# A change to a kernel

A Trainium2 kernel in raw Bass. Each change is traced through the code before it is run; then its result is given, and at the end why.

## The inputs

From the reference program:

~~~python
D_MODEL = 1024
BATCH = 1
SEQ = 512
DEPTH = 2
N_MIXERS = 2
N_A_LAYERS = (DEPTH + 1) // 2
N_B_LAYERS = DEPTH // 2
GLA_HEADS = 4
GLA_DK = (D_MODEL // 2) // GLA_HEADS
GLA_DV = D_MODEL // GLA_HEADS
GLA_GATE_RANK = 16
GLA_GATE_NORM = 16.0
GLA_CHUNK = 64
GLA_QK = GLA_HEADS * GLA_DK
GLA_V = GLA_HEADS * GLA_DV
GLA_IN = 2 * GLA_QK + 2 * GLA_V + 2 * GLA_GATE_RANK
DIFF_HEADS = 8
DIFF_DH = D_MODEL // DIFF_HEADS // 2
DIFF_QK = DIFF_HEADS * 2 * DIFF_DH
DIFF_V = DIFF_HEADS * 2 * DIFF_DH
DIFF_IN = 2 * DIFF_QK + DIFF_V
Q_BLOCK = 128
REL_BUCKETS = 32
REL_MAX_DIST = 128
D_FF = 2816
EPS = 1e-6
DEPTH_2 = 1
D_MIX = D_MODEL
D_LRU = D_MIX // 2
D_ATTN = D_MIX - D_LRU
LRU_BLOCKS = 8
LRU_BLOCK_W = D_LRU // LRU_BLOCKS
CONV_W = 4
LRU_C = 8.0
N_HEADS = 8
HEAD_DIM = D_ATTN // N_HEADS
MOBA_BLOCK = 256
MOBA_TOPK = 3
Q_CHUNK = 16
D_IN = 2 * D_LRU + 4 * D_ATTN
_drawn_inputs = setup_inputs
def setup_inputs(seed=0):
    out = dict(first_inputs(seed))
    for name, value in second_inputs(seed + 1).items():
        if name != "x":
            out[name + "_2"] = value
    return out
def setup_inputs(seed=0):
    import zlib
    import numpy as np
    out = dict(_drawn_inputs(seed))
    spreads = {}
    factors = {'gla_o_norm_g': 4.255,
     'diff_qk_norm_g': 4.24,
     'diff_subln_g': 6.512,
     'b_ada_2': 6.687,
     'norm_g_2': 7.795,
     'conv_b_2': 30.914,
     'lru_ba_2': 64.0,
     'lru_bi_2': 64.0,
     'q_norm_g_2': 8.0,
     'k_norm_g_2': 8.0}
    for name, (base, spread) in spreads.items():
        noise = np.random.default_rng([zlib.crc32(name.encode()), seed]).standard_normal(out[name].shape)
        drawn = base * np.exp(spread * noise) if base else spread * noise
        out[name] = __import__('jax').numpy.asarray(drawn.astype(out[name].dtype))
    for name, factor in factors.items():
        out[name] = (out[name] * factor).astype(out[name].dtype)
    return out
~~~

## The kernel

This version passes the check below. Parts that the changes do not touch are left out, as marked.

~~~python
from contextlib import ExitStack
import numpy as np
import concourse.bass as bass
from concourse import mybir
F32 = mybir.dt.float32
F32R = mybir.dt.float32r
I32 = mybir.dt.int32
ALU = mybir.AluOpType
ACT = mybir.ActivationFunctionType
D = 1024
S = 512
KT = D // 128
# ... lines 13 to 16 left out
NSLOT = 4
FF_PARTS = ((0, 12), (12, 10))
LEVELS = (1, 2, 4, 8, 16, 32, 64, 128, 256)
# ... lines 20 to 25 stand in the diff
COLS = {}
_n = 0
for _name, _k in (
    ("norm_g", 48), ("b_gate", 8), ("o_norm_g", 2), ("qk_g", 2), ("lam_vecs", 4), ("subln_g", 1), ("table", 8),
# ... lines 30 to 38 left out
    def wait_ge(self, sem, value):
        if self.seen.get(sem.name, 0) < value:
            self.engine.wait_ge(sem, value)
            self.seen[sem.name] = value
class Weights:
    def __init__(self):
        self.panels, self.units, self.stage = [], [], {}
# ... lines 46 to 54 left out
        for half in (0, 1):
# ... lines 56 to 98 left out
        for half in range(2):
# ... lines 100 to 106 left out
def fill(units):
    n, left = 0, []
    for tag, i, more in units:
        for half in range(2):
            n += 1
            at = [("half", tag, i, half)]
            for w in [w for w in left if w[0] <= n]:
                left.remove(w)
                at.append(("later", w[1], w[2], w[3]))
                if w[3] < w[4]:
                    left.append((n + 1, w[1], w[2], w[3] + 1, w[4]))
            if half and more:
                left.append((n + 1, tag, i, 1, more))
            yield at
    at = []
    while left:
        for w in list(left):
            left.remove(w)
            at.append(("later", w[1], w[2], w[3]))
            if w[3] < w[4]:
                left.append((w[0], w[1], w[2], w[3] + 1, w[4]))
    yield at
def gla_steps():
    steps = [("half", t, 0, half) for t in ("lr", "q", "k") for half in (0, 1)]
    for h in range(4):
        units = [("q", h + 1, 0), ("k", h + 1, 0)] if h < 3 else []
        units += [("v", 2 * h, 1), ("v", 2 * h + 1, 1), ("g", 2 * h, 0), ("g", 2 * h + 1, 0)]
        filler = fill(units)
        for step in range(11):
# ... lines 136 to 138 left out
            if h < 3 or step % 4 != 3 and step < 9:
                steps += next(filler, [])
                if step == 0 and h < 3:
                    steps += next(filler, [])
        steps.append(("head", h, 11))
        for at in filler:
            steps += at
    steps += [("y", n) for n in range(6)]
    steps += [("output", 3, 1), ("begin", 0, 6), ("begin", 1, 6), ("output", 3, 2), ("y", 6), ("y", 7)]
# ... lines 148 to 178 stand in the diff
    def qkv(h):
        return [("q", h, 2), ("k", h, 2), ("v", h, 1)]
    g = [("gate", n, 2) for n in GATES]
    return ([("xl", k, 2) for k in range(4)] + qkv(0) + qkv(1) + g[0:3] + qkv(2) + g[3:4] + qkv(3) + g[4:])
def hybrid_steps():
    filler = fill(hybrid_units())
    steps, piece = [], 0
# ... lines 186 to 190 left out
    behind = []
    for n in range(34):
# ... lines 193 to 196 left out
        behind = []
# ... lines 198 to 218 left out
x_hi x_lo sq sq_first sq_last norm lnb
f_g f_silu f_u f_p f_ah f_al f_x out_x
zero onehot bias_mm bias_rows bias_vec bias_rep
# ... lines 222 to 229 stand in the diff
""".split()
def build(nc, a):
    with ExitStack() as ctx:
        sem = {n: ctx.enter_context(nc.semaphore(n)) for n in SEMS}
        def sb(name, shape, dt=F32, where=ctx):
            return where.enter_context(nc.sbuf_tensor("sb_" + name, shape, dt))
        psum = [ctx.enter_context(nc.psum_tensor(f"ps{i}", [128, 512], F32)) for i in range(8)]
# ... lines 237 to 244 left out
        rb = sb("rb", [128, S])
        lnb = sb("lnb", [128, S])
        sqs = sb("sqs", [128, S])
        sq = sb("sq", [128, S])
        small = sb("small", [128, 96])
        ada = sb("ada", [128, 24])
        ones, ident, blk = cst[:, 0, :], cst[:, 1, :], cst[:, 2, :]
# ... lines 252 to 260 left out
        with ExitStack() as mem:
# ... lines 262 to 276 left out
            GV = [t_(f"v{i}", [128, 4, 256]) for i in range(2)]
# ... lines 278 to 302 left out
        with ExitStack() as mem:
# ... lines 304 to 310 left out
            HV = [t_(f"v{i}", [128, 4, 128]) for i in range(2)]
# ... lines 312 to 319 left out
        XH, XL = tiles_of(xh), tiles_of(xl)
# ... lines 321 to 323 left out
        def col(name, i=0):
            return par[:, COLS[name][0] + i:COLS[name][0] + i + 1]
# ... lines 326 to 340 left out
        NU = len(W.units)
        first_out = {"gla": first["ffn1"] - KT, "diff": first["ffn3"] - KT, "hybrid": NU - KT}
# ... lines 343 to 355 left out
        GS, DS, HS = gla_steps(), diff_steps(), hybrid_steps()
        g_unit = {(s[1], s[2]): n for n, s in enumerate(s for s in GS if s[0] == "half" and s[3] == 0)}
        d_unit = {(s[1], s[2]): n for n, s in enumerate(s for s in DS if s[0] == "half" and s[3] == 0)}
        h_unit = {(s[1], s[2]): n for n, s in enumerate(s for s in HS if s[0] == "half" and s[3] == 0)}
        h_units = list(h_unit)
        n_gate = rank(GATES)
# ... lines 362 to 369 stand in the diff
        def ln_done(key):
            return 2 * n_rsqrt[key] - 1
        def rsqrt_done(key):
            return 2 * n_rsqrt[key]
        sq_done = {}
        for n, adds in enumerate((9, 15, 15, 15, 15, 15, 11)):
            sq_done[n] = sq_done.get(n - 1, 0) + adds
# ... lines 377 to 417 left out
        def act_program(e):
            w = Waits(e)
            table = ["ln_exp"]
            def act(out, in_, func, scale=1.0, bias=0.0, accum=None):
                if func in (ACT.Exp, ACT.Ln):
                    if table[0] != "ln_exp":
                        e.preload_act_table_set("natural_log_exp_and_others")
                    table[0] = "ln_exp"
                elif func in (ACT.Silu, ACT.Sigmoid, ACT.Tanh, ACT.Sqrt):
                    table[0] = func
                if accum is None:
                    return e.activation(out, in_, func, bias=bias, scale=scale)
                return e.activation(out, in_, func, bias=bias, scale=scale, accum_out=accum)
# ... lines 431 to 444 left out
            def rsqrt_into(out, src, n, key):
                w.wait_ge(sem["par"], 16)
                w.wait_ge(sem["lnb"], ln_done(key) - 1)
                act(lnb[:, :], src, ACT.Ln, scale=1.0 / n, bias=col("eps")).then_inc(sem["lnb"], 1)
                w.wait_ge(sem["lnb"], ln_done(key))
                act(out, lnb[:, :], ACT.Exp, scale=-0.5).then_inc(sem["lnb"], 1)
# ... lines 451 to 477 left out
                            w.wait_ge(sem["sq"], sq_done[6])
                            act((sq, rb)[m - KT + 2][:, :], x[:, m, :], ACT.Square).then_inc(sem["sq_last"], 1)
            def project_out(name, begun, n, norm):
                for m in range(KT):
                    u = first_out[name] + m
                    w_hi(u)
                    if m < begun:
                        w_hi(u + 1)
                    if m == KT - 1 and norm is not None:
                        for t in range(KT - 1):
                            w.wait_ge(sem["out_x"], n * KT + t + 1)
                            w.wait_ge(sem["out_k"], n * KT + t + 1)
                            x_hi(norm, t)
                if norm is not None:
                    w.wait_ge(sem["out_x"], n * KT + KT)
                    w.wait_ge(sem["out_k"], n * KT + KT)
                    x_hi(norm, KT - 1)
# ... lines 495 to 552 left out
            def level(h, li):
                n, B = 9 * h + li, LEVELS[li]
                Q, K = eq[n % 2], ek[n % 2]
                def half(arr, which):
                    return arr[:, :].rearrange("p (n two b) -> p n two b", two=2, b=B)[:, :, which, :]
# ... lines 558 to 575 left out
            def scores(h, i, ring):
                B = 0 if i == 0 else LEVELS[i - 1]
                A = at[h % 2]
# ... lines 579 to 590 left out
                else:
                    rows = A[:, 0:2048].rearrange("p (n c) -> p n c", c=512)
                    for g in range(2):
# ... lines 594 to 596 left out
                        act(rows[:, 2 * g:2 * g + 2, (1 - g) * 256:(2 - g) * 256],
                            b[:, :].rearrange("p (n c) -> p n c", c=256), ACT.Copy).then_inc(sem["g_atc"], 1)
            def diff():
                u = first["diff"]
                for s in DS:
                    if s[0] == "half":
                        _, tag, h, half = s
                        w_hi(u + half)
                        u += half
                        if s == ("half", "q", 0, 1):
# ... lines 607 to 639 stand in the diff
                    elif s[0] == "attend":
# ... lines 641 to 648 stand in the diff
                        w.wait_ge(sem["d_turn"], n + 1)
                        if n >= 4:
                            w.wait_ge(sem["d_pv"], n // 4)
# ... lines 652 to 669 stand in the diff
                        used(w, first_out["diff"] - 1)
                        act(xh[:, n, :], O[:, n, :], ACT.Copy).then_inc(sem["d_yhi"], 1)
                    elif s[0] == "begin":
                        w_hi(u)
            def hybrid():
                u = first["hybrid"]
                norm_factor(6, HYB_MISC)
                for m in range(KT):
                    w.wait_ge(sem["h_z"], m + 1)
                    act(xh[:, m, :], (hpb[:2] + hrq)[m % 4][:, :], ACT.Identity,
                        bias=ada[:, m:m + 1]).then_inc(sem["h_hi"], 1)
# ... lines 681 to 757 left out
            def recurrence(piece):
# ... lines 759 to 768 left out
                elif piece == 2:
                    w.wait_ge(sem["h_tanh"], 4)
                    for t in range(4):
                        act(rg[:, t, :], rg[:, t, :], ACT.Exp,
                            scale=small[:, 24 + t:25 + t]).then_inc(sem["h_a"], 1)
# ... lines 774 to 790 left out
            ffn(0)
            gla()
            project_out("gla", 4, 0, 2)
# ... lines 794 to 800 stand in the diff
            act(s_, s_, ACT.Exp, scale=-1.0).then_inc(sem["sp_act"], 1)
            act(small[:, 8:16], cols("c"), ACT.Silu).then_inc(sem["silu_c"], 1)
            ffn(3)
            hybrid()
            project_out("hybrid", 4, 2, None)
        def dve_program(e):
            w = Waits(e)
            made = [0]
            def w_lo(n_used_now):
                while made[0] < min(n_used_now + NSLOT, NU):
# ... lines 811 to 813 left out
                    hi, lo = whi[u % NSLOT][:, 0:nk, :], wlo[u % NSLOT][:, 0:nk, :]
# ... lines 815 to 822 left out
            def ffn(f):
# ... lines 824 to 826 left out
                for part, (k0, n) in enumerate(FF_PARTS):
                    for j in range(n):
# ... lines 829 to 833 left out
                        w.wait_ge(sem["lnb"], rsqrt_done(("norm", NORM_OF_FFN[f])))
# ... lines 835 to 847 left out
                        w.wait_ge(sem["f_p"], J + 1)
                        e.tensor_tensor(al[:, j, :], v[:, :], ah[:, j, :].bitcast(F32),
                                        ALU.subtract).then_inc(sem["f_al"], 1)
                        if f == 1 and part == 0 and j == 3:
                            for k in range(2):
                                w.wait_ge(sem["bias_mm"], k + 1)
                                e.tensor_copy(bias_rows[:, k * 512:(k + 1) * 512],
                                              psum[(FFN_AUX, FFN_NORM)[k]][0:8, :]).then_inc(sem["bias_rows"], 1)
                        if f == 3 and j % 2:
                            ada_pair(pairs)
                            pairs += 1
                    for m in range(KT):
                        w_lo(u)
                        w_lo(u + 1)
# ... lines 862 to 872 left out
            def ada_pair(n):
# ... lines 874 to 878 left out
                if n < 12:
# ... lines 880 to 885 left out
                    for t in range(1, KT):
                        w.wait_ge(sem["ada_col"], KT * n + t)
                        e.scalar_tensor_tensor(out=acc[:, :], in0=rawt[:, t, :], scalar=small[:, 8 + t:9 + t],
                                               in1=acc[:, :], op0=ALU.mult, op1=ALU.add).then_inc(sem["ada_col"], 1)
            def project_out(name, begun, n, norm):
                for m in range(KT):
                    u = first_out[name] + m
                    w_lo(u)
                    if m < begun:
                        w_lo(u + 1)
                    if m == KT - 1 and norm is not None:
                        for t in range(KT - 1):
# ... lines 898 to 904 stand in the diff
                        e.scalar_tensor_tensor(out=x[:, m, :], in0=b, scalar=ada[:, 16 + m:17 + m], in1=x[:, m, :],
                                               op0=ALU.mult, op1=ALU.add).then_inc(sem["out_x"], 1)
                if norm is not None:
                    w.wait_ge(sem["out_x"], n * KT + KT)
                    x_lo(norm, KT - 1)
# ... lines 910 to 921 left out
                        w.wait_ge(sem["lnb"], rsqrt_done(("norm", 1)))
# ... lines 923 to 951 left out
                            w.wait_ge(sem["lnb"], rsqrt_done(("g_o", h)))
# ... lines 953 to 985 left out
            def level(h, li):
                n, B = 9 * h + li, LEVELS[li]
                Q, K = eq[n % 2], ek[n % 2]
                N = S // (2 * B)
                tcur, tnext = (ta, tb) if li % 2 == 0 else (tb, ta)
                def half(arr, which):
                    return arr[:, :].rearrange("p (n two b) -> p n two b", two=2, b=B)[:, :, which, :]
# ... lines 993 to 1037 left out
                        "p (n c) -> p n c", c=128)).then_inc(sem["g_at"], 1)
                ring[0] += 1
            def diff():
# ... lines 1041 to 1047 stand in the diff
                for s in DS:
                    if s[0] == "half":
                        _, tag, h, half = s
# ... lines 1051 to 1055 left out
                        used(w, u - 1)
                        w.wait_ge(sem["lnb"], rsqrt_done(("norm", 4)))
                        if tag == "v":
# ... lines 1059 to 1096 stand in the diff
                                               op0=ALU.mult, op1=ALU.mult).then_inc(sem["d_y"], 1)
                    elif s[0] == "y":
                        n = s[1]
                        w.wait_ge(sem["d_yhi"], n + 1)
                        e.tensor_tensor(xl[:, n, :], O[:, n, :], xh[:, n, :].bitcast(F32),
                                        ALU.subtract).then_inc(sem["d_ylo"], 1)
                    elif s[0] == "begin":
                        w_lo(u)
            def zero_halves(parts):
                for i in range(2):
# ... lines 1107 to 1127 stand in the diff
                w.wait_ge(sem["d_neg"], 1)
                e.tensor_tensor(st[:, 7:8], st[:, 7:8], lam[:, 4:5], ALU.mult).then_inc(sem["d_comb"], 1)
                e.tensor_scalar(p0[:, :], p0[:, :], st[:, 6:7], None, ALU.mult).then_inc(sem["d_comb"], 1)
                w.wait_ge(sem["d_comb"], 4 * n + 3)
                e.scalar_tensor_tensor(out=p0[:, :], in0=p1[:, :], scalar=st[:, 7:8], in1=p0[:, :], op0=ALU.mult,
                                       op1=ALU.add).then_inc(sem["d_comb"], 1)
            def lru_constants():
                ex, s_, s2, q = small[:, 32:36], small[:, 36:40], small[:, 40:44], small[:, 44:48]
                lm = cols("lru_lam")
                count = [0]
# ... lines 1138 to 1161 left out
                w.wait_ge(sem["lnb"], rsqrt_done(("norm", 6)))
# ... lines 1163 to 1204 left out
                        w.wait_ge(sem["lnb"], rsqrt_done(("h" + tag, i)))
# ... lines 1206 to 1282 left out
            for k, m in enumerate((6, 7)):
                w.wait_ge(sem["sq_first"], 2 * k + 1)
                e.tensor_tensor(lnb[:, :], x[:, m, :], x[:, m, :], ALU.mult).then_inc(sem["sq_first"], 1)
                w.wait_ge(sem["sq_first"], 2 * k + 2)
                e.tensor_tensor(rb[:, :], rb[:, :], lnb[:, :], ALU.add).then_inc(sem["sq_first"], 1)
            ffn(0)
            gla()
            project_out("gla", 4, 0, 2)
# ... lines 1291 to 1297 stand in the diff
            project_out("hybrid", 4, 2, None)
        def pe_program(e):
            w = Waits(e)
            def mm(out, lhsT, rhs, start, stop, skip=False):
                return e.matmul(out, lhsT, rhs, start=start, stop=stop, skip_group_check=skip)
            def turned(bank, src, n, dst_sem):
                for c in range(n):
                    ins = e.transpose(psum[bank][:, c * 128:(c + 1) * 128], src[:, c * 128:(c + 1) * 128], ident)
                ins.then_inc(dst_sem, 1)
            def rows(u, t0, t1, bank, H, L, ready, start, stop, k0=0):
                hi, lo = whi[u % NSLOT], wlo[u % NSLOT]
                lo_done(w, u)
                for t in range(t0, t1):
                    k = k0 + t
                    w.wait_ge(sem[ready[0]], ready[1] + k + 1)
                    mm(psum[bank][:, :], hi[:, t, :], H[k], start and t == t0, False)
                    mm(psum[bank][:, :], hi[:, t, :], L[k], False, False)
                    ins = mm(psum[bank][:, :], lo[:, t, :], H[k], False, stop and t == t1 - 1)
                    if u in by_row:
                        ins.then_inc(sem["out_k"], 1)
                    elif t == W.units[u][2] - 1:
                        ins.then_inc(sem["w_used"], 1)
            def norm_sums(n, bank):
                w.wait_ge(sem["cst"], 16)
                w.wait_ge(sem["sq"], sq_done[n])
# ... lines 1323 to 1352 left out
                            w.wait_ge(sem["lnb"], ln_done(("norm", 2)))
# ... lines 1354 to 1376 left out
            def project_out(name, got, n, H, L, ready):
                for m in range(KT):
                    u = first_out[name] + m
                    k = got.get(m, 0)
                    if m >= 4:
                        w.wait_ge(sem["out_x"], n * KT + m - 3)
                    rows(u, k, KT, OUT_RING[m % 4], H, L, (ready, 0), k == 0, True)
# ... lines 1384 to 1387 left out
                    w.wait_ge(sem["lnb"], ln_done(("g_o", key[1])))
                else:
                    w.wait_ge(sem["lnb"], ln_done(("norm", 1)))
            def gla():
# ... lines 1392 to 1394 left out
                for s in GS:
# ... lines 1396 to 1426 left out
                    elif s[0] == "output":
                        _, h, phase = s
                        A = at[h % 2]
# ... lines 1430 to 1467 left out
            def scores(h, i, ring):
                n = 9 * h + i - 1
                if i == 0:
                    Q, K = qs[h % 2], ks[h % 2]
                    w.wait_ge(sem["g_q"], h + 1)
                    w.wait_ge(sem["g_k"], h + 1)
                else:
                    Q, K = eq[n % 2], ek[n % 2]
                    w.wait_ge(sem["g_mq"], n + 1)
                    w.wait_ge(sem["g_mk"], n + 1)
                if i <= 8:
# ... lines 1479 to 1481 left out
                    for t, o in enumerate((0, 1, 2, 3) if i < 8 else (1, 0, 3, 2)):
                        ins = mm(b[:, t * 128:(t + 1) * 128], K[:, t * 128:(t + 1) * 128], Q[:, o * 128:(o + 1) * 128],
# ... lines 1484 to 1486 left out
                for g in range(2):
# ... lines 1488 to 1490 left out
                    for t in range(2):
                        j = 2 * g + t
                        ins = mm(b[:, t * 256:(t + 1) * 256], K[:, j * 128:(j + 1) * 128],
                                 Q[:, (1 - g) * 256:(2 - g) * 256], True, True)
                    ins.then_inc(sem["g_level"], 1)
            def diff_misc_free(key):
                if key[0] == "lam":
# ... lines 1498 to 1507 stand in the diff
                u = first["diff"]
                misc, in_free, got = None, [], {}
                for s in DS:
                    if s[0] == "half":
                        _, tag, h, half = s
# ... lines 1513 to 1522 stand in the diff
                        u += half
# ... lines 1524 to 1540 stand in the diff
                        w.wait_ge(sem["d_lam"], 3)
                        mm(psum[DIF_MISC][:, 0:2], ones, lam[:, 0:2], True, True).then_inc(sem["d_lam_mm"], 1)
                        misc = s
                    elif s[0] == "attend":
# ... lines 1545 to 1551 stand in the diff
                            if i >= 3:
                                w.wait_ge(sem["d_max"], i - 2)
                            b = psum[DIF_RING[i % 3]][:, :]
                            mm(b, q[:, q0:q0 + 128], kk[:, :], True, False)
                            mm(b, q[:, q0:q0 + 128], kl[:, :], False, True).then_inc(sem["d_score"], 1)
                    elif s[0] == "turn":
                        n = s[1]
                        w.wait_ge(sem["d_comb"], 4 * n + 4)
# ... lines 1560 to 1590 stand in the diff
                elif key[1] == "v":
                    w.wait_ge(sem["h_vrow"], key[2] + 1)
                else:
                    w.wait_ge(sem["lnb"], ln_done(("h" + key[1], key[2])))
            def hybrid():
                u = first["hybrid"]
                misc, got = None, {}
# ... lines 1598 to 1682 left out
                    e.tensor_tensor(sqs[:, :], x[:, 0, :], x[:, 0, :], ALU.mult).then_inc(sem["sq"], 1)
                    n_sq[0] += 1
                    return
                w.wait_ge(sem["sq"], n_sq[0])
                e.tensor_tensor(sq[:, :], x[:, m, :], x[:, m, :], ALU.mult).then_inc(sem["sq"], 1)
                w.wait_ge(sem["sq"], n_sq[0] + 1)
                e.tensor_tensor(sqs[:, :], sqs[:, :], sq[:, :], ALU.add).then_inc(sem["sq"], 1)
# ... lines 1690 to 1705 left out
                w.wait_ge(sem["bias_rows"], 2)
# ... lines 1707 to 1715 left out
                    w.wait_ge(sem["d_max"], 8 * (h - 1))
# ... lines 1717 to 1815 left out
    half = np.arange(128) // 64
# ... lines 1817 to 1855 left out
~~~

## The check

Each version is built for the chip and then run in the instruction-level simulator with its race detector on. The run must end, and the outputs must be finite and agree with the reference within bounds. A version can fail by a data race, a semaphore race, a deadlock, NaN or inf, wrong values, a read of memory that it has not written, or a refusal by the build. The simulator fills memory that was never written with NaN and refuses most reads of bytes that still belong to an earlier tile.

## Change 1, to the kernel above

~~~diff
--- before.py
+++ after.py
@@ -20,6 +20,7 @@
 FFN_RING = (4, 5, 6, 7, 2, 3)
 FFN_NORM, FFN_AUX = 0, 1
 OUT_RING = (0, 1, 2, 3)
+DIF_OUT = (0, 1, 3, 2, 4, 5, 6, 7)
 GLA_IN, GLA_RING, GLA_MISC, GLA_O = (0, 1), (2, 3, 4), 5, (6, 7)
 DIF_IN, DIF_RING, DIF_TURN, DIF_MISC, DIF_PV = (0, 1), (2, 3, 4), 5, 6, 7
 HYB_IN, HYB_RING, HYB_TURN, HYB_MISC, HYB_PV = (0, 1, 2), (3, 4), 5, 6, 7
@@ -148,31 +149,73 @@
     steps += [("begin", 2, 6), ("begin", 3, 6)]
     return steps
 def diff_steps():
-    filler = fill([(t, h, m) for h in range(8) for t, m in (("q", 2), ("k", 2), ("v", 1))])
-    steps = []
-    for k in range(7):
-        steps += next(filler)
-        if k == 3:
+    steps, due, count = [], [], [0]
+    def half(tag, h, k, quick=False):
+        steps.append(("half", tag, h, k))
+        if k:
+            lag = 1 if quick else 2
+            if tag == "v":
+                due.append((count[0] + 1, ("vT", h)))
+            else:
+                due.extend([(count[0] + lag, ("ss", tag, h)), (count[0] + lag + 1, ("qk", tag, h)),
+                            (count[0] + lag + (1 if quick else 2), ("lo", tag, h))])
+        for d in [d for d in due if d[0] <= count[0]]:
+            due.remove(d)
+            steps.append(d[1])
+        count[0] += 1
+    def later():
+        steps.extend(d[1] for d in due)
+        due.clear()
+    for tag, h in (("q", 0), ("k", 0), ("v", 0), ("q", 1)):
+        half(tag, h, 0)
+        half(tag, h, 1)
+        if (tag, h) == ("k", 0):
             steps.append(("lam",))
-    behind = []
-    for n in range(34):
-        if n < 32:
-            steps.append(("attend", n))
-        for _ in range((n + 1) * 39 // 26 - n * 39 // 26 if n < 26 else 1):
-            steps += next(filler, [])
-        steps += [("output", h, phase) for h, phase in behind]
-        behind = [(h, 2) for h, phase in behind if phase == 1]
-        steps += [("y", k) for k in {28: (0, 1), 29: (2, 3), 30: (4, 5), 32: (6,)}.get(n, ())]
-        if n in (31, 33):
-            steps.append(("begin", n // 33, 6 + n // 33))
-        if n >= 2:
+    for h in range(7):
+        n = 4 * h
+        units = [("k", h + 1), ("v", h + 1)] + ([("q", h + 2)] if h < 6 else [])
+        halves = [(t, u, k) for t, u in units for k in (0, 1)]
+        quick = h == 6
+        steps.append(("attend", n))
+        if n:
+            steps.append(("comb", n - 1))
+        if h >= 2:
+            steps.append(("o", h - 2))
+        half(*halves[0])
+        if n:
             steps.append(("turn", n - 2))
-            if n % 4 == 1:
-                h = (n - 2) // 4
-                behind.append((h, 1))
-                if h < 6:
-                    steps.append(("bias", h + 2))
-    steps += [("begin", 2, 7), ("output", 7, 1), ("begin", 3, 7), ("output", 7, 2), ("y", 7)]
+        half(*halves[1], quick)
+        steps += [("attend", n + 1), ("comb", n)]
+        half(*halves[2])
+        if n:
+            steps.append(("turn", n - 1))
+        steps += [("attend", n + 2), ("comb", n + 1)]
+        half(*halves[3])
+        if quick:
+            later()
+        if h:
+            steps.append(("pv", h - 1))
+        steps.append(("turn", n))
+        if h < 6:
+            half(*halves[4])
+        else:
+            steps += [("y", k) for k in range(5)]
+        steps += [("attend", n + 3), ("comb", n + 2)]
+        if h < 6:
+            half(*halves[5])
+        else:
+            steps.append(("begin", 0, 5))
+        steps.append(("turn", n + 1))
+        if h:
+            steps.append(("oss", h - 1))
+        if h + 2 < 8:
+            steps.append(("bias", h + 2))
+    steps += [("attend", 28), ("comb", 27), ("o", 5), ("y", 5), ("begin", 1, 5), ("turn", 26),
+              ("attend", 29), ("comb", 28), ("more", 0, 6), ("more", 1, 6), ("turn", 27),
+              ("attend", 30), ("comb", 29), ("pv", 6), ("turn", 28),
+              ("attend", 31), ("comb", 30), ("begin", 2, 6), ("oss", 6), ("turn", 29), ("comb", 31), ("o", 6),
+              ("y", 6), ("begin", 3, 6), ("turn", 30), ("begin", 4, 6), ("turn", 31), ("more", 0, 7), ("more", 1, 7),
+              ("more", 2, 7), ("pv", 7), ("more", 3, 7), ("more", 4, 7), ("oss", 7), ("begin", 5, 7), ("o", 7), ("y", 7)]
     return steps
 GATES = (4, 5, 0, 1, 2, 3, 6, 7)
 def hybrid_units():
@@ -222,8 +265,9 @@
 ada0 ada1 ada_col ada_mm ada_add silu_c sp_act sp
 g_w2 g_mask g_lr g_q g_k g_v g_vT g_vrow g_g g_silu g_zmm g_zadd g_zact g_z g_x0
 g_dk g_dq g_exp g_mk g_c g_x g_t g_mq g_level g_at g_atc g_o g_osq g_oss g_on g_y g_yhi g_ylo
-d_bias0 d_bias1 d_lam d_lam_mm d_lam_e d_neg d_qb d_sq d_ss d_qk d_hi d_part d_v d_vT d_vrow
-d_score d_max d_neg_max d_exp d_comb d_turn d_pt d_pv d_osq d_oss d_y d_yhi d_ylo
+d_bias0 d_bias1 d_lam d_lam_mm d_lam_e d_neg d_qb_q d_qb_k d_sq_q d_sq_k d_ss_q d_ss_k d_qk_q d_qk_k
+d_hi_q d_hi_k d_lo_q d_lo_k d_v d_vT d_vrow
+d_score d_max d_exp d_comb d_turn d_pt d_pv d_osq d_oss d_y d_yhi d_ylo
 causal lru_w gs h_z h_hi h_conv h_gmm h_gates h_r h_i h_ix h_tanh h_a h_ln h_m h_sqrt h_one h_b h_scan
 h_sq h_ss h_qk h_part h_v h_vT h_vrow h_score h_max h_neg_max h_exp h_comb h_turn h_pt h_pv h_ya
 h_gact h_gmin h_gexp h_gate h_yl h_y h_yhi h_ylo stored
@@ -362,8 +406,7 @@
         rsqrt = [("norm", 0), ("norm", 1)]
         rsqrt += [("g_o", s[1]) for s in GS if s[0] == "output" and s[2] == 2]
         rsqrt += [("norm", 2), ("norm", 3), ("norm", 4)]
-        rsqrt += [s[1:3] if s[0] == "later" else ("d_o", s[1]) for s in DS
-                  if s[0] == "later" and s[1] in "qk" and s[3] == 1 or s[0] == "output" and s[2] == 2]
+        rsqrt += [s[1:3] if s[0] == "ss" else ("d_o", s[1]) for s in DS if s[0] in ("ss", "oss")]
         rsqrt += [("norm", 5), ("norm", 6)]
         rsqrt += [("h" + s[1], s[2]) for s in HS if s[0] == "later" and s[1] in "qk" and s[3] == 1]
         n_rsqrt = rank(rsqrt)
@@ -607,33 +650,37 @@
                             norm_factor(4, DIF_MISC)
                         if half and tag in "qk":
                             j = "qk".index(tag)
-                            w.wait_ge(sem["d_qb"], 2 * h + j + 1)
+                            w.wait_ge(sem["d_qb_" + tag], h + 1)
                             if h:
-                                w.wait_ge(sem["d_ss"], 2 * h + j - 1)
-                            act(dsq[j][:, :], qb[j][:, :], ACT.Square).then_inc(sem["d_sq"], 1)
-                    elif s[0] == "later" and s[1] == "v":
-                        h = s[2]
+                                w.wait_ge(sem["d_ss_" + tag], h)
+                            act(dsq[j][:, :], qb[j][:, :], ACT.Square).then_inc(sem["d_sq_" + tag], 1)
+                    elif s[0] == "ss":
+                        _, tag, h = s
+                        w.wait_ge(sem["d_ss_" + tag], h + 1)
+                        if h:
+                            w.wait_ge(sem["d_qk_" + tag], h)
+                        rsqrt_into(drq["qk".index(tag)][:, :], psum[DIF_MISC][:, :], 64, (tag, h))
+                    elif s[0] == "qk":
+                        _, tag, h = s
+                        j = "qk".index(tag)
+                        w.wait_ge(sem["d_qk_" + tag], h + 1)
+                        if h >= 2:
+                            w.wait_ge(sem["d_score"], 8 * (h - 1))
+                        for k in range(2):
+                            own = slice(64 * k, 64 * k + 64)
+                            act(dparts[h % 2][2 * j + k][own, :], qb[j][own, :],
+                                ACT.Copy).then_inc(sem["d_hi_" + tag], 1)
+                        for k in range(2 * j):
+                            own, other = slice(64 * k, 64 * k + 64), slice(64 - 64 * k, 128 - 64 * k)
+                            act(dparts[h % 2][2 + k][other, :], qb[j][own, :],
+                                ACT.Copy).then_inc(sem["d_hi_" + tag], 1)
+                    elif s[0] == "vT":
+                        h = s[1]
                         w.wait_ge(sem["d_vT"], h + 1)
                         if h >= 2:
                             w.wait_ge(sem["d_pv"], h - 1)
                         act(DV[h % 2][:, :, :], psum[DIF_MISC][:, :].rearrange("p (s c) -> p s c", c=128),
                             ACT.Copy).then_inc(sem["d_vrow"], 1)
-                    elif s[0] == "later" and s[3] == 1:
-                        _, tag, h, _ = s
-                        j = "qk".index(tag)
-                        w.wait_ge(sem["d_ss"], 2 * h + j + 1)
-                        if h:
-                            w.wait_ge(sem["d_qk"], 2 * h + j - 1)
-                        rsqrt_into(drq[j][:, :], psum[DIF_MISC][:, :], 64, (tag, h))
-                    elif s[0] == "later":
-                        _, tag, h, _ = s
-                        j = "qk".index(tag)
-                        w.wait_ge(sem["d_qk"], 2 * h + j + 1)
-                        if h >= 2:
-                            w.wait_ge(sem["d_score"], 8 * (h - 1))
-                        for k in range(2):
-                            own = slice(64 * k, 64 * k + 64)
-                            act(dparts[h % 2][2 * j + k][own, :], qb[j][own, :], ACT.Copy).then_inc(sem["d_hi"], 1)
                     elif s[0] == "lam":
                         w.wait_ge(sem["d_lam_mm"], 1)
                         act(lam[:, 2:4], psum[DIF_MISC][:, 0:2], ACT.Exp).then_inc(sem["d_lam_e"], 1)
@@ -641,8 +688,8 @@
                         n = s[1]
                         for k in range(2):
                             buf, st = dpb[n % 3][k], dst[n % 3]
-                            w.wait_ge(sem["d_neg_max"], 2 * n + k + 1)
-                            act(buf[:, :], buf[:, :], ACT.Exp, bias=st[:, 2 + k:3 + k],
+                            w.wait_ge(sem["d_max"], 2 * n + k + 1)
+                            act(buf[:, :], buf[:, :], ACT.Exp, scale=-1.0, bias=st[:, k:k + 1],
                                 accum=st[:, 4 + k:5 + k]).then_inc(sem["d_exp"], 1)
                     elif s[0] == "turn":
                         n = s[1]
@@ -652,18 +699,18 @@
                         act(DPT[:, :, n % 4 * 128:n % 4 * 128 + 128],
                             psum[DIF_TURN][:, :].rearrange("p (c q) -> p c q", q=128),
                             ACT.Copy).then_inc(sem["d_pt"], 1)
-                    elif s[0] == "output":
-                        _, h, phase = s
-                        if phase == 1:
-                            w.wait_ge(sem["d_pv"], h + 1)
-                            if h:
-                                w.wait_ge(sem["d_oss"], h)
-                            act(sq[:, :], psum[DIF_PV][:, :], ACT.Square).then_inc(sem["d_osq"], 1)
-                        else:
-                            w.wait_ge(sem["d_oss"], h + 1)
-                            if h:
-                                w.wait_ge(sem["d_y"], h)
-                            rsqrt_into(sqs[:, :], psum[DIF_MISC][:, :], 128, ("d_o", h))
+                    elif s[0] == "pv":
+                        h = s[1]
+                        w.wait_ge(sem["d_pv"], h + 1)
+                        if h:
+                            w.wait_ge(sem["d_oss"], h)
+                        act(sq[:, :], psum[DIF_PV][:, :], ACT.Square).then_inc(sem["d_osq"], 1)
+                    elif s[0] == "oss":
+                        h = s[1]
+                        w.wait_ge(sem["d_oss"], h + 1)
+                        if h:
+                            w.wait_ge(sem["d_y"], h)
+                        rsqrt_into(sqs[:, :], psum[DIF_MISC][:, :], 128, ("d_o", h))
                     elif s[0] == "y":
                         n = s[1]
                         w.wait_ge(sem["d_y"], n + 1)
@@ -794,7 +841,7 @@
             ffn(1)
             ffn(2)
             diff()
-            project_out("diff", 4, 1, 5)
+            project_out("diff", 6, 1, 5)
             lm, s_ = cols("lru_lam"), small[:, 32:36]
             act(s_, lm, ACT.Abs).then_inc(sem["sp_act"], 1)
             w.wait_ge(sem["sp_act"], 1)
@@ -898,7 +945,7 @@
                             w.wait_ge(sem["out_x"], n * KT + t + 1)
                             x_lo(norm, t)
                     used(w, u)
-                    b = psum[OUT_RING[m % 4]][:, :]
+                    b = psum[DIF_OUT[m] if name == "diff" else OUT_RING[m % 4]][:, :]
                     if norm is not None:
                         e.tensor_tensor(x[:, m, :], b, x[:, m, :], ALU.add).then_inc(sem["out_x"], 1)
                     else:
@@ -1041,7 +1088,7 @@
                 u = first["diff"]
                 c0 = COLS["lam_vecs"][0]
                 zero_halves(dparts)
-                e.tensor_scalar(lam[:, 6:7], col("qk_g", 0), 0.125, None, ALU.mult).then_inc(sem["d_lam"], 1)
+                e.tensor_scalar(lam[:, 6:7], col("qk_g", 0), -0.125, None, ALU.mult).then_inc(sem["d_lam"], 1)
                 e.tensor_scalar(lam[:, 7:8], col("subln_g"), 1.0 - LAM_INIT, None, ALU.mult).then_inc(sem["d_lam"], 1)
                 e.tensor_tensor(lam[:, 0:2], par[:, c0:c0 + 4:2], par[:, c0 + 1:c0 + 4:2],
                                 ALU.mult).then_inc(sem["d_lam"], 1)
@@ -1059,38 +1106,50 @@
                             w.wait_ge(sem["d_vT"], h)
                             e.tensor_tensor(dvt[:, :], b[:, :], rb[:, :], ALU.mult).then_inc(sem["d_v"], 1)
                         else:
-                            j = "qk".index(tag)
                             if h:
-                                w.wait_ge(sem["d_part"], 6 * (h - 1) + (2, 6)[j])
-                            e.tensor_tensor(qb[j][:, :], b[:, :], rb[:, :], ALU.mult).then_inc(sem["d_qb"], 1)
-                    elif s[0] == "later" and s[1] in "qk" and s[3] == 1:
-                        _, tag, h, _ = s
+                                w.wait_ge(sem["d_lo_" + tag], 2 * h)
+                                w.wait_ge(sem["d_hi_" + tag], (2 if tag == "q" else 4) * h)
+                            e.tensor_tensor(qb["qk".index(tag)][:, :], b[:, :], rb[:, :],
+                                            ALU.mult).then_inc(sem["d_qb_" + tag], 1)
+                    elif s[0] == "qk":
+                        _, tag, h = s
                         j = "qk".index(tag)
                         g = lam[:, 6:7] if j == 0 else col("qk_g", 1)
                         w.wait_ge(sem["lnb"], rsqrt_done((tag, h)))
                         w.wait_ge(sem["d_lam"], 3)
                         e.scalar_tensor_tensor(out=qb[j][:, :], in0=qb[j][:, :], scalar=g, in1=drq[j][:, :],
-                                               op0=ALU.mult, op1=ALU.mult).then_inc(sem["d_qk"], 1)
-                    elif s[0] == "later" and s[1] in "qk":
-                        _, tag, h, _ = s
+                                               op0=ALU.mult, op1=ALU.mult).then_inc(sem["d_qk_" + tag], 1)
+                    elif s[0] == "lo":
+                        _, tag, h = s
                         j = "qk".index(tag)
-                        w.wait_ge(sem["d_qk"], 2 * h + j + 1)
+                        w.wait_ge(sem["d_qk_" + tag], h + 1)
                         for k in range(2):
                             own, other = slice(64 * k, 64 * k + 64), slice(64 - 64 * k, 128 - 64 * k)
                             hi = dparts[h % 2][2 * j + k]
-                            w.wait_ge(sem["d_hi"], 4 * h + 2 * j + k + 1)
                             lo = dparts[h % 2][4 + k][own, :] if j else hi[other, :]
+                            w.wait_ge(sem["d_hi_" + tag], (4 if j else 2) * h + k + 1)
                             e.tensor_tensor(lo, qb[j][own, :], hi[own, :].bitcast(F32),
-                                            ALU.subtract).then_inc(sem["d_part"], 1)
-                            if j:
-                                e.tensor_copy(hi[other, :], qb[j][own, :]).then_inc(sem["d_part"], 1)
+                                            ALU.subtract).then_inc(sem["d_lo_" + tag], 1)
                     elif s[0] == "lam":
                         w.wait_ge(sem["d_lam_e"], 1)
                         e.scalar_tensor_tensor(out=lam[:, 4:5], in0=lam[:, 3:4], scalar=-LAM_INIT, in1=lam[:, 2:3],
                                                op0=ALU.add, op1=ALU.subtract).then_inc(sem["d_neg"], 1)
                     elif s[0] == "attend":
-                        attend(s[1])
-                    elif s[0] == "output" and s[2] == 2:
+                        n = s[1]
+                        h, qt = n // 4, n % 4
+                        for k in range(2):
+                            i = 2 * n + k
+                            w.wait_ge(sem["d_score"], i + 1)
+                            w.wait_ge(sem[f"d_bias{h % 2}"], 16 * (h // 2 + 1))
+                            if n >= 3:
+                                w.wait_ge(sem["d_turn"], n - 2)
+                            e.tensor_tensor_reduce(dpb[n % 3][k][:, :], psum[DIF_RING[i % 3]][:, :],
+                                                   bt[h % 2][:, 384 - 128 * qt:896 - 128 * qt], 1.0, 3.0e38,
+                                                   ALU.subtract, ALU.min,
+                                                   dst[n % 3][:, k:k + 1]).then_inc(sem["d_max"], 1)
+                    elif s[0] == "comb":
+                        comb(s[1])
+                    elif s[0] == "o":
                         h = s[1]
                         w.wait_ge(sem["lnb"], rsqrt_done(("d_o", h)))
                         e.scalar_tensor_tensor(out=O[:, h, :], in0=psum[DIF_PV][:, :], scalar=lam[:, 7:8], in1=sqs[:, :],
@@ -1107,21 +1166,8 @@
                     for k in range(2):
                         other = slice(64 - 64 * k, 128 - 64 * k)
                         e.memset(parts[i][4 + k][other, :].bitcast(F32), 0.0).then_inc(sem["zero"], 1)
-            def attend(n):
-                h, qt = n // 4, n % 4
+            def comb(n):
                 p0, p1, st = *dpb[n % 3], dst[n % 3]
-                for k in range(2):
-                    i = 2 * n + k
-                    w.wait_ge(sem["d_score"], i + 1)
-                    w.wait_ge(sem[f"d_bias{h % 2}"], 16 * (h // 2 + 1))
-                    if n >= 3:
-                        w.wait_ge(sem["d_turn"], n - 2)
-                    e.tensor_tensor_reduce(dpb[n % 3][k][:, :], psum[DIF_RING[i % 3]][:, :],
-                                           bt[h % 2][:, 384 - 128 * qt:896 - 128 * qt], 1.0, -3.0e38, ALU.add, ALU.max,
-                                           st[:, k:k + 1]).then_inc(sem["d_max"], 1)
-                    w.wait_ge(sem["d_max"], i + 1)
-                    e.tensor_scalar(st[:, 2 + k:3 + k], st[:, k:k + 1], -1.0, None,
-                                    ALU.mult).then_inc(sem["d_neg_max"], 1)
                 w.wait_ge(sem["d_exp"], 2 * n + 2)
                 e.reciprocal(st[:, 6:8], st[:, 4:6]).then_inc(sem["d_comb"], 1)
                 w.wait_ge(sem["d_comb"], 4 * n + 1)
@@ -1291,7 +1337,7 @@
             ffn(1)
             ffn(2)
             diff()
-            project_out("diff", 4, 1, 5)
+            project_out("diff", 6, 1, 5)
             lru_constants()
             ffn(3)
             hybrid()
@@ -1498,10 +1544,10 @@
                     w.wait_ge(sem["d_lam_e"], 1)
                 elif key[0] == "half":
                     w.wait_ge(sem["lnb"], ln_done(("norm", 4)))
-                elif key[0] == "output":
+                elif key[0] == "oss":
                     w.wait_ge(sem["lnb"], ln_done(("d_o", key[1])))
-                elif key[1] == "v":
-                    w.wait_ge(sem["d_vrow"], key[2] + 1)
+                elif key[0] == "vT":
+                    w.wait_ge(sem["d_vrow"], key[1] + 1)
                 else:
                     w.wait_ge(sem["lnb"], ln_done(key[1:3]))
             def diff():
@@ -1513,10 +1559,7 @@
                         k = d_unit[tag, h]
                         if half == 0 and k >= 2:
                             t, n = in_free[k - 2]
-                            if t == "v":
-                                w.wait_ge(sem["d_v"], n + 1)
-                            else:
-                                w.wait_ge(sem["d_qb"], 2 * n + "qk".index(t) + 1)
+                            w.wait_ge(sem["d_v" if t == "v" else "d_qb_" + t], n + 1)
                         if half == 0:
                             in_free.append((tag, h))
                         rows(u, 4 * half, 4 * half + 4, DIF_IN[k % 2], XH, XL, ("x_lo", 32), half == 0, half == 1)
@@ -1524,17 +1567,17 @@
                         if s == ("half", "q", 0, 1):
                             norm_sums(4, DIF_MISC)
                             misc = s
-                    elif s[0] == "later" and s[1] == "v":
+                    elif s[0] == "vT":
                         diff_misc_free(misc)
-                        w.wait_ge(sem["d_v"], s[2] + 1)
+                        w.wait_ge(sem["d_v"], s[1] + 1)
                         turned(DIF_MISC, dvt, 4, sem["d_vT"])
                         misc = s
-                    elif s[0] == "later" and s[3] == 1:
-                        _, tag, h, _ = s
-                        j = "qk".index(tag)
+                    elif s[0] == "ss":
+                        _, tag, h = s
                         diff_misc_free(misc)
-                        w.wait_ge(sem["d_sq"], 2 * h + j + 1)
-                        mm(psum[DIF_MISC][:, :], blk, dsq[j][:, :], True, True).then_inc(sem["d_ss"], 1)
+                        w.wait_ge(sem["d_sq_" + tag], h + 1)
+                        mm(psum[DIF_MISC][:, :], blk, dsq["qk".index(tag)][:, :], True,
+                           True).then_inc(sem["d_ss_" + tag], 1)
                         misc = s
                     elif s[0] == "lam":
                         diff_misc_free(misc)
@@ -1545,7 +1588,9 @@
                         n = s[1]
                         h, q0 = n // 4, n % 4 * 128
                         w.wait_ge(sem["zero"], 4)
-                        w.wait_ge(sem["d_part"], 6 * h + 6)
+                        w.wait_ge(sem["d_lo_q"], 2 * h + 2)
+                        w.wait_ge(sem["d_lo_k"], 2 * h + 2)
+                        w.wait_ge(sem["d_hi_k"], 4 * h + 4)
                         for k in range(2):
                             i = 2 * n + k
                             q, kk, kl = dparts[h % 2][k], dparts[h % 2][2 + k], dparts[h % 2][4 + k]
@@ -1560,31 +1605,47 @@
                         if n:
                             w.wait_ge(sem["d_pt"], n)
                         turned(DIF_TURN, dpb[n % 3][0], 4, sem["d_turn"])
-                    elif s[0] == "output":
-                        _, h, phase = s
-                        if phase == 1:
-                            w.wait_ge(sem["d_vrow"], h + 1)
-                            w.wait_ge(sem["d_pt"], 4 * h + 4)
-                            if h:
-                                w.wait_ge(sem["d_y"], h)
-                            for c in range(4):
-                                ins = mm(psum[DIF_PV][:, :], DV[h % 2][:, c, :], DPT[:, c, :], c == 0, c == 3)
-                            ins.then_inc(sem["d_pv"], 1)
-                        else:
-                            diff_misc_free(misc)
-                            w.wait_ge(sem["d_osq"], h + 1)
-                            mm(psum[DIF_MISC][:, :], ones, sq[:, :], True, True).then_inc(sem["d_oss"], 1)
-                            misc = s
+                    elif s[0] == "pv":
+                        h = s[1]
+                        w.wait_ge(sem["d_vrow"], h + 1)
+                        w.wait_ge(sem["d_pt"], 4 * h + 4)
+                        if h:
+                            w.wait_ge(sem["d_y"], h)
+                        for c in range(4):
+                            ins = mm(psum[DIF_PV][:, :], DV[h % 2][:, c, :], DPT[:, c, :], c == 0, c == 3)
+                        ins.then_inc(sem["d_pv"], 1)
+                    elif s[0] == "oss":
+                        h = s[1]
+                        diff_misc_free(misc)
+                        w.wait_ge(sem["d_osq"], h + 1)
+                        mm(psum[DIF_MISC][:, :], ones, sq[:, :], True, True).then_inc(sem["d_oss"], 1)
+                        misc = s
                     elif s[0] == "begin":
                         _, m, k = s
-                        if m < 2:
-                            w.wait_ge(sem["d_qb"], 16)
-                            w.wait_ge(sem["d_v"], 8)
-                        else:
-                            w.wait_ge(sem["d_max"], 64)
+                        out_bank_free(m)
                         got[m] = k
-                        rows(first_out["diff"] + m, 0, k, OUT_RING[m], XH, XL, ("d_ylo", 0), True, False)
-                project_out("diff", got, 1, XH, XL, "d_ylo")
+                        rows(first_out["diff"] + m, 0, k, DIF_OUT[m], XH, XL, ("d_ylo", 0), True, False)
+                    elif s[0] == "more":
+                        _, m, k = s
+                        rows(first_out["diff"] + m, got[m], k, DIF_OUT[m], XH, XL, ("d_ylo", 0), False, False)
+                        got[m] = k
+                for m in range(KT):
+                    if m not in got:
+                        out_bank_free(m)
+                    k = got.get(m, 0)
+                    rows(first_out["diff"] + m, k, KT, DIF_OUT[m], XH, XL, ("d_ylo", 0), k == 0, True)
+            def out_bank_free(m):
+                if m < 2:
+                    w.wait_ge(sem["d_qb_k"], 8)
+                    w.wait_ge(sem["d_v"], 8)
+                elif m < 5:
+                    w.wait_ge(sem["d_max"], (62, 64, 63)[m - 2])
+                elif m == 5:
+                    w.wait_ge(sem["d_pt"], 32)
+                elif m == 6:
+                    w.wait_ge(sem["lnb"], ln_done(("d_o", 7)))
+                else:
+                    w.wait_ge(sem["d_y"], 8)
             def hyb_misc_free(key):
                 if key is None:
                     w.wait_ge(sem["lnb"], ln_done(("norm", 6)))
~~~

### Trace

1. The hunks, in order.
- `DIF_OUT = (0, 1, 3, 2, 4, 5, 6, 7)` gives the diff output projection all eight PSUM banks.
- `diff_steps` is rewritten: new step kinds `ss`, `qk`, `lo`, `vT`, `comb`, `pv`, `oss`, `o`, `more`. `begin` now covers m = 0 to 5.
- `SEMS`: the q and k semaphores are split, `d_part` becomes `d_lo_q`/`d_lo_k`, and `d_neg_max` goes.
- `rsqrt` is ranked by `ss` and `oss`.
- ACT: Square, rsqrt, hi copies (now also into the `other` halves of k), vT, Exp with `scale=-1.0`, and `pv`/`oss`.
- ACT and DVE call `project_out("diff", 6, 1, 5)`, and DVE reads `DIF_OUT[m]`.
- DVE: gain `-0.125`, new `qb` waits, `lo`, `tensor_tensor_reduce` with subtract and min, and `comb` split off.
- PE: the waits are renamed, `more` is added, the last loop is inlined, and `out_bank_free` is new.

2. Is the sign change consistent? `lam[:, 6:7]` holds minus the old gain, so the bank holds -s. The reduce forms -s - bias = -(s + bias), and its min is -max. Exp evaluates exp(-1·buf + st[k]) = exp(s + bias - max). The start value 3.0e38 suits a min. The values agree, and dropping the negated maximum loses nothing that the printed lines read, because ACT now reads `st[:, k:k + 1]` behind `d_max >= 2n+k+1`.

3. Do the hi and lo counts match? For q, ACT makes 2 increments per head. For k it makes 2 own copies and then 2 other copies, so 4. DVE `lo` waits for `(4 if j else 2) * h + k + 1`: for k at h = 0 that is 1 and 2, at h = 3 it is 13 and 14, and at h = 7 it is 29 and 30, each being the matching own copy. PE `attend` waits for `d_lo_q` and `d_lo_k` at 2h+2 and `d_hi_k` at 4h+4. The q hi copies are covered through `d_lo_q`, which waited on them. The `qb` rewrite at head h waits for `d_lo` 2h and `d_hi` 2h or 4h, so both readers of head h-1 are done. The Square reader precedes `d_ss`, the rsqrt and `d_qk`.

4. Could a reused `dparts` tile be overwritten while scores read it? At h >= 2 ACT waits for `d_score` 8(h-1), which is all eight scores of head h-2 and earlier. The lo writes follow through `d_hi`. The moved copy into `[other, :]` sits behind the same wait.

5. Does the unit order still fit the weight stream? The prologue gives q0, k0, v0, q1. Head h then gives k(h+1), v(h+1), q(h+2), and h = 6 gives k7, v7. That is 4 + 18 + 2 = 24 units, in the former order q, k, v per head. After the last half `u` is `first["diff"] + 24`. The name `first_out["diff"] = first["ffn3"] - KT` places the eight output units next, so this `u` equals `first_out["diff"]`; call it F.

6. Output banks: m = 2 uses bank 3. Score i uses `DIF_RING[i % 3]`: i = 61 is bank 3, 62 is bank 4, 63 is bank 2. `out_bank_free` waits `d_max` for 62, 64 and 63 for m = 2, 3 and 4, which release scores 61, 63 and 62 in banks 3, 2 and 4. m = 5 uses the turn bank after `d_pt` 32. m = 6 and m = 7 wait for the last `d_o` Ln and `d_y` 8. The banks are free when written.

7. PSUM banks are not the only resource of a begun output. `rows` reads `whi[u % NSLOT]` and `wlo[u % NSLOT]`, with `NSLOT = 4`. How many outputs are open at once? The tail of `diff_steps` reads: begin 0 (k=5), begin 1 (5), more 0 and 1 (6), begin 2, begin 3, turn 30, begin 4, turn 31, more 0 to 2 (7), pv 7, and so on. Unit F+4 has the slot of unit F, since (F+4) % 4 = F % 4.

8. Has unit F finished when PE reaches `("begin", 4, 6)`? Its rows so far are t = 0..4 and t = 5. `w_used` is incremented only at `t == W.units[u][2] - 1`, which for an output projection over KT rows is t = 7. Row 6 comes with `("more", 0, 7)`, and row 7 only in the loop `for m in range(KT)` after all steps. Both are later on the same PE stream. So unit F is still needed and unreleased.

9. What does PE wait for at begin 4? `rows` calls `lo_done(w, u)` with u = F+4, that is, for DVE to have made the low part of that unit. The body of `lo_done` is left out; its call precedes the first reading of `lo`, and this step takes it as that wait.

10. Can DVE have made it? `w_lo(n)` runs `while made[0] < min(n_used_now + NSLOT, NU)`. At every `begin` step DVE calls `w_lo(u)` with u = F, so the made units end at F+3. DVE has no branch for `more`, and `u` does not grow at `begin`. The first call that can reach F+4 is `w_lo(u + 1)` at m = 0 in `project_out`, which comes after `diff()` returns. The passing schedule began only m = 0..3, exactly F to F+3; the new one begins F+4 and F+5.

11. Does DVE get to `project_out` while PE stands at begin 4? Its list still has `("o", 7)`, which waits for `rsqrt_done(("d_o", 7))`. ACT produces that at `("oss", 7)` after `d_oss >= 8`. PE issues that matmul at `("oss", 7)`, behind begin 4. ACT likewise has `("turn", 31)` waiting on a PE transpose issued after begin 4. The ring is PE (low part of F+4) → DVE (`o` 7) → ACT (`oss` 7) → PE.

12. Would an earlier fill help? The refill lines 811 to 822 are left out, but unit F+4 cannot lawfully enter the slot before row 7 of unit F, and that row is behind begin 4 on PE too. ACT's `w_hi(u)` at `begin` is likewise called with F. The changed argument 6 acts only inside `project_out`, so it does not break the ring.

13. Is anything reached before this point? The ACT order `ss` then `qk`, the DVE order `qk` then `lo`, and PE `ss` all follow the same list. `misc` keys `ss`, `vT`, `oss`, `lam` and `half` each find a branch of `diff_misc_free`. At the last `quick` head, the steps of k7 come with the v7 halves and `later()` flushes vT 7, all before `attend` 28. `comb` n precedes `turn` n everywhere: comb 26 is before turn 26, comb 31 before turn 31. `attend` n+3 on DVE waits for `d_turn` n+1, and turn n is listed before attend n+3 (turn 28 before attend 31). No earlier stop shows, and ACT's 64-partition shifted copies keep dim 0 as the partition axis.

14. The numerics, semaphore splits and PSUM banks hold as far as printed. The fault is the fifth simultaneously open output unit over four weight slots: PE waits at `("begin", 4, 6)` for a low part that DVE makes only after `diff()`. This holds on every schedule, since each stream is in program order, so the forecast is a hang.

Verdict before the run: it deadlocks (chance of passing: 4 in 100).

### Result

The version was refused by the build.

~~~text
AssertionError: tensor_tensor_reduce: (op0=subtract, op1=min) has no custom-DVE op; supported combos are [('add', 'add'), ('add', 'max'), ('add', 'min'), ('mult', 'add'), ('mult', 'max'), ('subtract', 'max')]
  line 1835, in build: @block.vector
  line 1837, in _: dve_program(e)
  line 1339, in dve_program: diff()
  line 1146, in diff: e.tensor_tensor_reduce(dpb[n % 3][k][:, :], psum[DIF_RING[i % 3]][:, :],
~~~

## Trying a fix

The message says no custom DVE op exists for `subtract` with `min`; the changed reduce in DVE's `attend` asks for it. The bank holds minus the score, so -s - bias must be reduced by min; among the listed pairs `add` with `min` does that once the bias is negated. `subtract` with `max` would give the positive maximum. `bias_rows` is the one printed point where the bias leaves PSUM, so one negation there likely reaches every `bt` tile. Steps 7 to 12 name a second fault: `("begin", 4, 6)` needs a fifth slot of four. The repair drops the two excess begins and `("more", 4, 7)`, and sets both `begun` counts to 4. The inlined PE loop also lost its `out_x` waits; one returns before bank 4 passes to `FFN_RING`.

~~~diff
--- before.py
+++ after.py
@@ -215,6 +215,6 @@
               ("attend", 30), ("comb", 29), ("pv", 6), ("turn", 28),
               ("attend", 31), ("comb", 30), ("begin", 2, 6), ("oss", 6), ("turn", 29), ("comb", 31), ("o", 6),
-              ("y", 6), ("begin", 3, 6), ("turn", 30), ("begin", 4, 6), ("turn", 31), ("more", 0, 7), ("more", 1, 7),
-              ("more", 2, 7), ("pv", 7), ("more", 3, 7), ("more", 4, 7), ("oss", 7), ("begin", 5, 7), ("o", 7), ("y", 7)]
+              ("y", 6), ("begin", 3, 6), ("turn", 30), ("turn", 31), ("more", 0, 7), ("more", 1, 7),
+              ("more", 2, 7), ("pv", 7), ("more", 3, 7), ("oss", 7), ("o", 7), ("y", 7)]
     return steps
 GATES = (4, 5, 0, 1, 2, 3, 6, 7)
@@ -842,5 +842,5 @@
             ffn(2)
             diff()
-            project_out("diff", 6, 1, 5)
+            project_out("diff", 4, 1, 5)
             lm, s_ = cols("lru_lam"), small[:, 32:36]
             act(s_, lm, ACT.Abs).then_inc(sem["sp_act"], 1)
@@ -899,6 +899,7 @@
                             for k in range(2):
                                 w.wait_ge(sem["bias_mm"], k + 1)
-                                e.tensor_copy(bias_rows[:, k * 512:(k + 1) * 512],
-                                              psum[(FFN_AUX, FFN_NORM)[k]][0:8, :]).then_inc(sem["bias_rows"], 1)
+                                e.tensor_scalar(bias_rows[:, k * 512:(k + 1) * 512],
+                                                psum[(FFN_AUX, FFN_NORM)[k]][0:8, :], -1.0, None,
+                                                ALU.mult).then_inc(sem["bias_rows"], 1)
                         if f == 3 and j % 2:
                             ada_pair(pairs)
@@ -1146,5 +1147,5 @@
                             e.tensor_tensor_reduce(dpb[n % 3][k][:, :], psum[DIF_RING[i % 3]][:, :],
                                                    bt[h % 2][:, 384 - 128 * qt:896 - 128 * qt], 1.0, 3.0e38,
-                                                   ALU.subtract, ALU.min,
+                                                   ALU.add, ALU.min,
                                                    dst[n % 3][:, k:k + 1]).then_inc(sem["d_max"], 1)
                     elif s[0] == "comb":
@@ -1338,5 +1339,5 @@
             ffn(2)
             diff()
-            project_out("diff", 6, 1, 5)
+            project_out("diff", 4, 1, 5)
             lru_constants()
             ffn(3)
@@ -1635,4 +1636,5 @@
                     k = got.get(m, 0)
                     rows(first_out["diff"] + m, k, KT, DIF_OUT[m], XH, XL, ("d_ylo", 0), k == 0, True)
+                w.wait_ge(sem["out_x"], KT + 5)
             def out_bank_free(m):
                 if m < 2:
~~~

The reduce now uses a listed pair, and min over -s + (-bias) is minus the maximum, which Exp already expects. Four open outputs fill units F to F+3, all made by `w_lo(F)`; the rest start after earlier ones finish. The wait for `out_x` 13 needs only units PE has already issued. The risks are left-out lines: another reader of the bias rows, a mask added after them, or a step list used by SP or Pool. Chance of passing: 72 in 100.

The patched version passed the check.

The pass confirms that `ALU.add, ALU.min` builds and that negating `bias_rows` yields the right values; the path to `bt` was a guess at left-out lines. One sentence of the try is wrong: with the bank at -s, `subtract` with `max` forms the maximum of -(s + bias), which is minus the minimum of s + bias and not the positive maximum. That pair is unfit here all the same. The patch cures the fault for the check (the patched version was not run on a chip). It gives up the early begins of outputs 4 and 5. No run tested alone whether those begins deadlock; the added `out_x` wait may be more order than needed.

## Why change 1 failed

The builder accepts only a listed pair of ALU operations in this call. The rule comes from the message, which refuses before any step is run. Before the change, `1.0, -3.0e38, ALU.add, ALU.max` was such a pair, and the sign was turned afterwards by a separate `tensor_scalar` into `st[:, 2 + k:3 + k]`. That left both the bank and the bias positive, so the reduce needed no subtraction.

On a chip. The build refuses this version, so no program exists and nothing reaches a chip.

The trace in hindsight. Step 2 is where it went wrong. It quoted the reduce with subtract and min, checked the signs and the start value, and closed with "The values agree". Whether the new pair is legal was not asked, though the same diff removes the old `ALU.add, ALU.max` in a later hunk, so an unproven combination was in plain view. Step 13 asked "Is anything reached before this point?" and looked at waits, order, the `misc` keys and the partition axis of the copies, not at which ALU pairs the build accepts. The verdict was right that the version fails, but it forecast a deadlock, and the build refused the version before any step could wait.

Steps 7 to 12 describe a second fault that no run showed: a fifth open output unit over `NSLOT = 4`, with `w_lo(u)` at `begin` stopping at F+3. It rests on the reading of `lo_done` given in step 9. The patched version no longer has that fifth unit, since `("begin", 4, 6)` and `("begin", 5, 7)` are gone, so its pass neither proves nor disproves the ring. Even if real, the ring needs a built program, so the refusal comes first. The recounts in steps 3, 5 and 6 hold.

To carry over. When a change alters the two ALU operations of a fused reduce such as `tensor_tensor_reduce`, check that exact pair against the combinations the builder supports before checking the algebra. A refusal by the build ranks ahead of any deadlock found later in the program.
